# A change to a kernel

A Trainium2 kernel in raw Bass. Each change is traced through the code before it is run; then its result is given, and at the end why.

## The inputs

From the reference program:

~~~python
D_MODEL = 1024
BATCH = 1
SEQ = 1024
DEPTH = 1
N_MEM = 256
D_MIX = D_MODEL
D_A = D_MIX // 4
D_B = D_MIX // 4
D_C = D_MIX // 2
H_A = 4
H_B = 4
H_C = 4
DH_A = D_A // H_A
DH_B = D_B // H_B
DH_C = D_C // H_C
CHUNK = 128
CONV_B = 31
CONV_C = 4
CONV_F = 3
N_XHEADS = 4
DH_X = D_MODEL // N_XHEADS
D_FF = ((8 * D_MODEL // 3 + 255) // 256) * 256
D_IN = 2 * D_A + 2 * D_B + 2 * D_C + 2 * H_C
RMS_EPS = 1e-6
LN_EPS = 1e-5
CHUNK_2 = 64
D_MIX_2 = D_MODEL
SWA_HEAD_DIM = 64
SWA_HEADS = (D_MIX_2 // 2) // SWA_HEAD_DIM
SWA_KV_HEADS = 2
SWA_WIDTH = SWA_HEADS * SWA_HEAD_DIM
SWA_KV_WIDTH = SWA_KV_HEADS * SWA_HEAD_DIM
WINDOW = 128
WINDOW_CHUNKS = WINDOW // CHUNK_2
HGRN_HEAD_DIM = 128
HGRN_WIDTH = D_MIX_2 - SWA_WIDTH
HGRN_HEADS = HGRN_WIDTH // HGRN_HEAD_DIM
IN_SIZES = (SWA_WIDTH, SWA_KV_WIDTH, SWA_KV_WIDTH,
            HGRN_WIDTH, HGRN_WIDTH, HGRN_WIDTH, HGRN_WIDTH)
D_IN_2 = sum(IN_SIZES)
IN_SPLITS = [int(v) for v in np.cumsum(IN_SIZES)[:-1]]
def setup_inputs(seed=0):
    out = dict(first_inputs(seed))
    for name, value in second_inputs(seed + 1).items():
        if name != "x":
            out[name + "_2"] = value
    return out
def setup_inputs(seed=0):
    import zlib
    import numpy as np
    out = dict(_drawn_inputs(seed))
    spreads = {}
    factors = {'b_igate': 42.587,
     'ln_a_g': 8.0,
     'ln_a_b': 8.0,
     'conv_b_b': 2.668,
     'gn_b_g': 5.74,
     'gn_b_b': 4.96,
     'conv_c_b': 2.8,
     'hn_c_g': 5.831,
     'skip_c': 8.0,
     'norm_x_g': 8.0,
     'norm_mem_g': 8.0,
     'norm_ffn_g': 3.353,
     'conv_f_b': 4.245,
     'sinks_2': 64.0,
     'hgrn_lb_2': 6.256}
    for name, (base, spread) in spreads.items():
        noise = np.random.default_rng([zlib.crc32(name.encode()), seed]).standard_normal(out[name].shape)
        drawn = base * np.exp(spread * noise) if base else spread * noise
        out[name] = __import__('jax').numpy.asarray(drawn.astype(out[name].dtype))
    for name, factor in factors.items():
        out[name] = (out[name] * factor).astype(out[name].dtype)
    return out
~~~

## The kernel

This version passes the check below. Parts that the changes do not touch are left out, as marked.

~~~python
from contextlib import ExitStack
import numpy as np
import concourse.bass as bass
from concourse import mybir
F32 = mybir.dt.float32
F32R = mybir.dt.float32r
U32 = mybir.dt.uint32
ACT = mybir.ActivationFunctionType
ALU = mybir.AluOpType
AX = mybir.AxisListType.X
P = 128
T = 1024
D = 1024
KT = D // P
HALF = 512
CH = 128
NCH = T // CH
# ... lines 18 to 20 left out
NH = 4
# ... lines 22 to 29 left out
BLOCK0, PROD0 = {}, {}
# ... lines 31 to 39 left out
COL = {}
_c = 0
for _name, _n in COLS:
    COL[_name] = _c
    _c += _n
NCOLS = _c
# ... lines 46 to 60 left out
class Chain:
    def __init__(self, eng, sem):
        self.eng, self.sem, self.n, self.turn = eng, sem, 0, 0
    def link(self, ins):
        ins.then_inc(self.sem, 1)
        self.n += 1
        self.eng.wait_ge(self.sem, self.turn + self.n)
    def enter(self, i, first, per):
        self.turn, self.start, self.per = (i - first) * per, self.n, per
    def leave(self, trips):
        assert self.n - self.start == self.per, self.n - self.start
        self.n, self.turn = self.start + trips * self.per, 0
def program(nc, ap):
    ctx = ExitStack()
    with ctx:
        semaphores = {}
        def s(name):
            if name not in semaphores:
                semaphores[name] = ctx.enter_context(nc.semaphore(name))
            return semaphores[name]
# ... lines 81 to 87 left out
        ctx.enter_context(nc.sbuf_tensor("arena", [P, arena_cols], F32))
# ... lines 89 to 107 left out
        TMP = place("tmp", [P, 4, T])
        rstd = place("rstd", [P, T])
        cst = place("cst", [P, NKEPT])
        phase = place("phase", [P, 512])
        cols = place("cols", [P, NCOLS])
        small = place("small", [P, 64])
# ... lines 114 to 119 left out
        lo_free = place("lo_free", [P, 4, T], over="act_lo", offset=4 * T)
        hi_free = place("hi_free", [P, 4, T], over="act_hi", offset=4 * T)
        G = ctx.enter_context(nc.psum_tensor("products", [P, 2, T], F32))
        N = ctx.enter_context(nc.psum_tensor("others", [P, 2, T], F32))
        def const(name, n=None):
            c = CST[name]
            return cst[:, c:c + (n or 128)]
# ... lines 127 to 129 left out
        def col(name, k):
            return cols[:, COL[name] + k:COL[name] + k + 1]
        Wc = W[:, :, :].rearrange("p k (c t) -> p k c t", t=CH)
        hic = act_hi[:, :, :].rearrange("p k (c t) -> p k c t", t=CH)
        loc = act_lo[:, :, :].rearrange("p k (c t) -> p k c t", t=CH)
        hicf = hi_as_f32.rearrange("p k (c t) -> p k c t", t=CH)
        Tc = TMP[:, :, :].rearrange("p k (c t) -> p k c t", t=CH)
        flat = W[:, :, :].rearrange("p k t -> p (k t)")
        tflat = TMP[:, :, :].rearrange("p k t -> p (k t)")
        sq = [TMP[:, 0, :], TMP[:, 1, :]]
        ssum, root = TMP[:, 2, :], TMP[:, 3, :]
        ident, ones, blk = const("ident"), const("ones"), const("blk")
        rowA, rowF, rowE, rowM = (TMP[:, n, :] for n in range(4))
        wq, wk, wv, wsT = (flat[:, 20 * T + 512 * n:20 * T + 512 * n + 512] for n in range(4))
        ml = lambda n, k=1: (flat[:, 512 * n:512 * (n + k)] if n < 8 else
                             flat[:, 8 * T + 512 * (n - 8):8 * T + 512 * (n - 8 + k)])
# ... lines 146 to 150 left out
        sel = phase[:, :].rearrange("p (h t) -> p h t", h=NH)
        bsb = place("bsb", [P, 2 * P])
        arow = place("arow", [P, P])
        bsv = bsb[:, :].rearrange("p (k t) -> p k t", k=2)
        Gf = G[:, :, :].rearrange("p a t -> p (a t)")
# ... lines 156 to 169 stand in the diff
            def load(b, slot):
                sp.dma_start(w_raw[:, slot, :], ap["wstream"][b]).then_inc(s(f"weights_loaded{slot}"), 16)
            load(0, 0)
            load(1, 1)
            with sp.Fori(2, NBLOCKS - 1, 2) as b:
# ... lines 175 to 181 left out
        def _(pool):
            pool.memset(small[:, 63:64], 0.0).then_inc(s("pool_zero"), 1)
            pool.wait_ge(s("pool_zero"), 1)
            zeros = small[:, 63:64].to_broadcast([P, KT * P])
            def split(b, turn, slot, low_only=False):
                if low_only:
                    pool.wait_ge(s("kv_high"), low_only(b) + 1)
                else:
                    pool.wait_ge(s(f"weights_loaded{slot}"), 16 * (turn + 1))
                    if not isinstance(b, int) or b >= 2:
                        pool.wait_ge(s("product_quarters"), 4 * (b - 1))
                    pool.tensor_tensor(w_hi[:, slot, :], w_raw[:, slot, :], zeros, ALU.add)\
                        .then_inc(s("weights_high"), 1)
                    pool.wait_ge(s("weights_high"), b + (1 - made_elsewhere[0]))
                pool.tensor_tensor(w_lo[:, slot, :], w_raw[:, slot, :], w_hi[:, slot, :].bitcast(F32),
                                   ALU.subtract).then_inc(s("weights_split"), 1)
            made_elsewhere = [0]
            def split_blocks(first, end, low_only=False):
                with pool.Fori(0, (end - first) // 2) as i:
                    for j in range(2):
                        split(i * 2 + (first + j), i + (first + j) // 2, (first + j) % 2, low_only)
                if (end - first) % 2:
                    split(end - 1, (end - 1) // 2, (end - 1) % 2, low_only)
                if low_only:
                    made_elsewhere[0] += end - first
            split(0, 0, 0)
            split(1, 0, 1)
# ... lines 209 to 214 left out
        def _(pe):
            def room(p):
                if not isinstance(p, int) or p >= 2:
                    pe.wait_ge(s("evacuated"), p - 1)
# ... lines 219 to 286 left out
            def gmlp():
                pe.wait_ge(s("ln_out"), 2)
                pe.wait_ge(s("evacuated"), PROD0["out1"])
# ... lines 290 to 349 left out
            def cross(x):
# ... lines 351 to 360 left out
                def chunk(c, slot, ahead=True):
# ... lines 362 to 369 left out
                    for k in range(KT):
                        for m in range(2):
                            last = pe.matmul(G[:, 0, k * P:(k + 1) * P], values[:, m, k * P:(k + 1) * P],
                                             pT[:, 2 * (k // 2) + m, :], start=(m == 0), stop=(m == 1))
                    last.then_inc(s("xa_out"), 1)
                pe.wait_ge(s("evacuated"), PROD0["xo" + x])
                scores(0, 0)
                scores(1, 1)
                with pe.Fori(0, (NCH - 2) // 2) as i:
                    for n in range(2):
                        chunk(i * 2 + n, n)
                chunk(NCH - 2, 0, False)
                chunk(NCH - 1, 1, False)
            def ffn(name):
                b, p = BLOCK0[name], PROD0[name]
# ... lines 385 to 389 left out
                def down(b, p, par, c):
                    for j in range(2):
                        pe.wait_ge(s("weights_split"), b + (j + 1))
                        for o in range(4):
# ... lines 394 to 397 left out
                            for k in range(2):
                                w = slice((2 * o + k) * P, (2 * o + k + 1) * P)
                                for h in range(2):
                                    t = slice(h * HALF, (h + 1) * HALF)
                                    for i, (a, x) in enumerate(((w_hi, g_hi), (w_hi, g_lo), (w_lo, g_hi))):
                                        last = pe.matmul(G[:, ps, t], a[:, ws, w], x[:, k, t],
                                                         start=(k == 0 and i == 0), stop=(k == 1 and i == 2))
                            last.then_inc(s("product_quarters"), 1)
                up(b, p, (b, p), norm_sums(name), name)
                with pe.Fori(1, FC) as c:
# ... lines 408 to 467 stand in the diff
                                      skip_group_check=True)
# ... lines 469 to 476 stand in the diff
            standardize("cf", [(blk, [W[:, 2, :]]), (blk, [W[:, 3, :]])], ("cb_done", [1, 2]))
            standardize("ln", [(ones, [W[:, 10, :], W[:, 11, :]])], ("gelus", [4]))
            gmlp()
            mlstm()
            standardize("hn", [(ones, [W[:, 4 + n, :]]) for n in range(4)], ("ml_h", [8] * 4))
            pe.wait_ge(s("y1_lo"), 8)
            gemm("out1", 8, None, after_two=memory_sums("1"))
            def attention(x):
                gemm("k" + x, 8, "m" + x, m_hi, m_lo, MEM)
                value_gemm("v" + x)
                gemm("q" + x, 8, "q" + x, after_two=norm_sums("q" + x))
                cross(x)
                pe.wait_ge(s("xa_o_lo"), NCH + 1 + XA0[x])
                gemm("xo" + x, 8, None)
            attention("1")
# ... lines 492 to 499 stand in the diff
            pe.wait_ge(s("sw_o_lo"), NCH + 1)
            gemm("out2", 8, None, after_two=memory_sums("2"))
            norm_sums("pm")()
            attention("2")
# ... lines 504 to 507 left out
        def _(act):
            chain = Chain(act, s("act_chain"))
            def apart():
                act.wait_ge(s("consts"), 32)
# ... lines 512 to 517 left out
            def roots(name, n=1, scale=1.0 / D, out=None):
                act.wait_ge(*(norm("token_sums", name, 1, 1) if name in NORMS else (s(name + "_token_sums"), n)))
                log = root if out is None else out
                chain.link(act.activation(log, N[:, 0, :], ACT.Ln, bias=epsc[:, 0:1], scale=scale))
                act.activation(rstd[:, :] if out is None else out, log, ACT.Exp, scale=-0.5)\
                   .then_inc(s("roots" if name in NORMS else name + "_root"), 1)
            def weights_high(x, n):
# ... lines 525 to 527 left out
                act.activation(w_hi[:, b % 2, :], w_raw[:, b % 2, :], ACT.Copy).then_inc(s("kv_high"), 1)
# ... lines 529 to 535 left out
            def standardize(name, jobs, div, affine):
                done = 0
                for n, tiles in enumerate(jobs):
# ... lines 539 to 543 left out
                    act.activation(W[:, 0, :], W[:, 0, :], ACT.Exp, scale=-0.5).then_inc(s("std_root"), 1)
# ... lines 545 to 574 left out
            act.activation(rowE[0:NH, :], rowE[0:NH, :], ACT.Ln, bias=1.0).then_inc(s("row_log"), 1)
            for n in range(2):
                act.wait_ge(s("evacuated"), E0 + 4 + n)
# ... lines 578 to 581 left out
            for n in range(4):
                act.wait_ge(s("evacuated"), E0 + 10 + n)
                act.activation(W[:, 8 + n, :], W[:, 8 + n, :], ACT.Gelu).then_inc(s("gelus"), 1)
            for n in range(4):
                act.wait_ge(s("evacuated"), E0 + 14 + n)
# ... lines 587 to 590 left out
            act.wait_ge(s("evacuated"), PROD0["out1"])
            act.wait_ge(s("cf_out"), 2)
            for n in range(2):
                act.activation(act_hi[:, 2 + n, :], W[:, 2 + n, :], ACT.Copy).then_inc(s("y1_hi"), 1)
# ... lines 595 to 599 left out
            for n in range(2):
                act.activation(W[:, 2 + n, :], G[:, n, :], ACT.Copy).then_inc(s("gm_tokens"), 1)
            for n in range(2):
                act.wait_ge(s("gm_y"), n + 1)
                act.activation(act_hi[:, n, :], W[:, n, :], ACT.Copy).then_inc(s("y1_hi"), 1)
# ... lines 605 to 607 left out
            with act.Fori(0, NCH) as c:
                act.wait_ge(s("ml_kept"), c + 1)
                apart()
                act.activation(xvs, Wc[:, 16:20, c, :], ACT.Copy).then_inc(s("ml_stage"), 1)
                act.activation(xcs, Wc[:, 4:8, c, :], ACT.Copy).then_inc(s("ml_stage"), 1)
                act.activation(arow[0:NH, :], rowAc[:, c, :], ACT.Copy).then_inc(s("ml_stage"), 1)
                act.wait_ge(s("ml_proj"), c + 1)
                act.activation(qT, Gb[0], ACT.Copy, scale=float(P) ** -0.5).then_inc(s("ml_qkv"), 1)
                act.activation(kT, Gb[1], ACT.Copy).then_inc(s("ml_qkv"), 1)
                act.activation(vt[:, :, 0:P], Gb[3], ACT.Copy).then_inc(s("ml_qkv"), 1)
                act.wait_ge(s("ml_spread"), c + 1)
                act.activation(winter, Nb[2], ACT.Exp).then_inc(s("ml_exp"), 1)
                act.wait_ge(s("ml_bounded"), c + 1)
                act.activation(Wt, Et, ACT.Exp).then_inc(s("ml_exp"), 1)
                act.activation(emm, Nb[3], ACT.Exp).then_inc(s("ml_exp"), 1)
                act.wait_ge(s("ml_num"), c + 1)
                act.activation(dn, Gb[1], ACT.Abs).then_inc(s("ml_den"), 1)
# ... lines 625 to 627 left out
            for n in range(4):
                act.wait_ge(s("ml_y"), n + 1)
                act.activation(act_hi[:, 4 + n, :], W[:, 4 + n, :], ACT.Copy).then_inc(s("y1_hi"), 1)
            act.wait_ge(s("y1_lo"), 8)
            def memory(x):
                mem = flat[:, 20 * T:22 * T]
                act.wait_ge(s(x + "_mem_in"), 16)
                act.activation(flat[:, 12 * T:14 * T], mem, ACT.Square).then_inc(s(x + "_mem_sq"), 1)
                act.wait_ge(s(x + "_mem_sums"), 1)
                chain.link(act.activation(W[:, 14, 0:MEM], N[:, 1, 0:MEM], ACT.Ln, bias=epsc[:, 0:1], scale=1.0 / D))
                act.activation(W[:, 14, 0:MEM], W[:, 14, 0:MEM], ACT.Exp, scale=-0.5).then_inc(s(x + "_mem_root"), 1)
# ... lines 639 to 642 left out
            def cross(x):
                qs = [TMP[:, n, :].rearrange("p (k t) -> p k t", k=KT) for n in (0, 3)]
                score_slots = [Nf[:, 0:T], G[:, 1, :]]
                pr, pT = TMP[:, 1, :], TMP[:, 2, :]
                queries_c = queries.rearrange("p k (c t) -> p k c t", t=CH)
                def stage(c, slot):
                    act.activation(qs[slot], queries_c[:, :, c, :], ACT.Copy).then_inc(s("xa_q_staged"), 1)
                def exps(c, slot):
                    act.wait_ge(s("xa_negmax"), c + 1 + XA0[x])
                    for h in range(NH):
                        last = act.activation(pr[:, h * MEM:(h + 1) * MEM], score_slots[slot][:, h * MEM:(h + 1) * MEM],
                                              ACT.Exp, bias=small[:, 4 + 12 * slot + h:5 + 12 * slot + h],
                                              accum_out=small[:, 8 + h:9 + h])
                    last.then_inc(s("xa_exps"), 1)
                def chunk(c, slot, ahead=2):
# ... lines 658 to 660 left out
                    act.activation(pT, N[:, 1, :], ACT.Copy).then_inc(s("xa_pT"), 1)
# ... lines 662 to 667 left out
                act.wait_ge(s("evacuated"), PROD0["xo" + x])
# ... lines 669 to 676 left out
            def ffn(name, two_tile_function):
                def hidden(c):
# ... lines 679 to 687 left out
                    for j in range(2):
                        act.wait_ge(s("ff_hidden"), 2 * c + j + 1 + FF0[name])
                        act.activation(g_hi[:, j, :], W[:, 16 + j, :], ACT.Copy).then_inc(s("ff_g_hi"), 1)
                hidden(0)
                with act.Fori(1, FC) as c:
                    hidden(c)
            ev = lambda name: (lambda k: (s("evacuated"), PROD0[name] + k + 1))
# ... lines 695 to 701 left out
            split_high("q1", h_tile, "x1", lambda k: (s("evacuated"), PROD0["k1"]), lambda k: weights_high("1", k))
# ... lines 703 to 707 left out
            split_high("ffn1", h_tile, "ffn1", lambda k: (s("evacuated"), PROD0["ffn1"]))
            roots("ffn1")
            ffn("ffn1", ACT.Gelu)
            last_tile = lambda k: (s("evacuated"), PROD0["z2"] - KT + k + 1)
# ... lines 712 to 723 left out
            for n in range(22):
                if n < 4 or 12 <= n < 16 or 4 <= n < 8:
                    act.wait_ge(s("evacuated"), PROD0["z2"] + n + 1)
                    act.activation(W[:, n, :], W[:, n, :], ACT.Sigmoid if 4 <= n < 8 else ACT.Silu)\
                       .then_inc(s("z2_act"), 1)
                if n == 7:
# ... lines 730 to 787 stand in the diff
                roots("hr", n + 1, 1.0 / P, W[:, 17, :])
                act.wait_ge(s("hr_y"), n + 1)
                act.activation(act_hi[:, 4 + n, :], W[:, n, :], ACT.Copy).then_inc(s("y2_hi"), 1)
            act.wait_ge(s("y2_lo"), 4)
            act.wait_ge(s("parked"), 16 * KT)
# ... lines 793 to 807 left out
            post("pm", "q2", "x2", ev("out2"), lambda k: weights_high("2", k))
# ... lines 809 to 815 left out
            squares("pf", y_tile, lambda k: (s("evacuated"), PROD0["ffn2"] + 12 * FC - KT + k + 1))
# ... lines 817 to 822 left out
        def _(dve):
            chain = Chain(dve, s("dve_chain"))
            link = chain.link
            def product(name, j, width=None):
                dve.wait_ge(s("product_quarters"), 4 * (j + (BLOCK0[name] + 1)) if not isinstance(j, int) else
# ... lines 828 to 830 left out
            def sums(name, k):
                dve.wait_ge(*norm("squares", name, k + 1))
                if k:
                    dve.wait_ge(*norm("squares_summed", name, k))
                    dve.tensor_tensor(ssum, ssum, sq[k % 2], ALU.add).then_inc(s("squares_summed"), 1)
# ... lines 836 to 839 left out
            def split_low(name, k, src, gain):
                dve.wait_ge(*operand_count("operand_hi", name, k + 1))
                dve.scalar_tensor_tensor(act_lo[:, k, :], src(k), col(gain, k), hi_as_f32[:, k, :], ALU.mult,
                                         ALU.subtract).then_inc(s("operand_lo"), 1)
            def low(name, k, tile, hi_count):
                dve.wait_ge(s(name + "_hi"), hi_count)
                dve.tensor_tensor(act_lo[:, k, :], tile, hi_as_f32[:, k, :], ALU.subtract).then_inc(s(name + "_lo"), 1)
# ... lines 847 to 870 left out
            def evacuate(j, dst):
                product("z1", j)
                dve.tensor_tensor(dst, slot("z1", j), rstd[:, :], ALU.mult).then_inc(s("evacuated"), 1)
# ... lines 874 to 887 left out
            dve.tensor_tensor(rowA, slot("z1", 0), rstd[:, :], ALU.mult).then_inc(s("evacuated"), 1)
            dve.wait_ge(s("evacuated"), 1)
# ... lines 890 to 922 left out
            dve.wait_ge(s("evacuated"), 9)
# ... lines 924 to 943 left out
            dve.tensor_tensor(wsT.rearrange("p (h t) -> p h t", h=NH), wsT.rearrange("p (h t) -> p h t", h=NH),
                              W[:, 0:1, 0:P].to_broadcast([P, NH, P]), ALU.mult).then_inc(s("ws_masked"), 1)
# ... lines 946 to 960 left out
            mask = const("ml_mask").rearrange("p (a t) -> p a t", a=1).to_broadcast([P, NH, P])
            with dve.Fori(0, NCH) as c:
                chain.enter(c, 0, 2)
                dve.wait_ge(s("ml_spread"), c + 1)
                dve.tensor_tensor(Et, Nb[0], mask, ALU.min).then_inc(s("ml_bounded"), 1)
# ... lines 966 to 973 left out
                dve.tensor_tensor(Pm, Nb[1], Wt, ALU.mult).then_inc(s("ml_weighted"), 1)
# ... lines 975 to 978 left out
                dve.tensor_tensor(Wc[:, 4:8, c, :], Gb[0], dn, ALU.mult).then_inc(s("ml_h"), 1)
# ... lines 980 to 985 left out
            dve.wait_ge(s("ml_h"), NCH)
            dve.wait_ge(s("ml_kept"), NCH + 1)
# ... lines 988 to 997 left out
            def memory(x):
# ... lines 999 to 1004 left out
                for k in range(KT):
                    dve.wait_ge(s(x + "_mem_hi"), k + 1)
                    dve.scalar_tensor_tensor(m_lo[:, k, :], m3[:, k, :], col("mem" + x, k), m_hi[:, k, :].bitcast(F32),
                                             ALU.mult, ALU.subtract).then_inc(s("mem_lo"), 1)
            def key(x, n):
                product("k" + x, n)
                dve.tensor_copy(keys[:, n, :], slot("k" + x, n)[:, 0:MEM]).then_inc(s("evacuated"), 1)
            def value(x, g):
                dve.wait_ge(s("product_quarters"), 4 * (BLOCK0["v" + x] + 4 * (g + 1)))
                dve.tensor_copy(values[:, :, g * HALF:(g + 1) * HALF], slot("v" + x, g).rearrange("p (m f) -> p m f", m=2))\
                   .then_inc(s("evacuated"), 1)
            def query_tiles(x):
                with dve.Fori(0, KT // 2) as n:
                    for j in range(2):
                        product("q" + x, n * 2 + j)
                        dve.scalar_tensor_tensor(queries[:, n * 2 + j, :], slot("q" + x, j), float(D // NH) ** -0.5,
                                                 rstd[:, :], ALU.mult, ALU.mult).then_inc(s("evacuated"), 1)
            def cross(x):
                score_slots = [Nf[:, 0:T], G[:, 1, :]]
                pr = TMP[:, 1, :].rearrange("p (h m) -> p h m", h=NH)
# ... lines 1025 to 1035 left out
                def low_part(c):
                    dve.wait_ge(s("xa_o_hi"), c + 1 + XA0[x])
                    dve.tensor_tensor(loc[:, :, c, :], G[:, 0, :].rearrange("p (k t) -> p k t", k=KT), hicf[:, :, c, :],
                                      ALU.subtract).then_inc(s("xa_o_lo"), 1)
# ... lines 1040 to 1052 left out
            def ffn(name, target, conv_tiles):
                cf = cols[:, COL["cf"]:COL["cf"] + 4 * FT].rearrange("p (c j) -> p c j", j=8)
                def hidden(c):
                    static = isinstance(c, int)
                    for j in range(4):
                        dve.wait_ge(s("product_quarters"), 24 * c + 4 * (BLOCK0[name] + 1 + j) if static
                                    else c * 24 + 4 * (BLOCK0[name] - 1 + j))
                        dve.tensor_tensor(TMP[:, j, :], slot(name, j), rstd[:, :], ALU.mult).then_inc(s("evacuated"), 1)
                        if j < 2:
                            dve.wait_ge(s("evacuated"), c * 12 + (PROD0[name] + j + 1) if static
# ... lines 1063 to 1072 left out
                    for j in range(2):
                        dve.wait_ge(s("evacuated"), c * 12 + (PROD0[name] + j + 3) if static
# ... lines 1075 to 1083 left out
                def add_down(c):
                    for o in range(KT):
                        first = 4 * (BLOCK0[name] + 8) + o + 1
                        dve.wait_ge(s("product_quarters"), c * 24 + (first - 24))
                        dve.tensor_tensor(target(o), target(o), slot(name, 4 + o), ALU.add).then_inc(s("evacuated"), 1)
# ... lines 1089 to 1098 left out
            def last_down(name, target, norm):
                for o in range(KT):
                    dve.wait_ge(s("product_quarters"), 4 * (BLOCK0[name] + 6 * FC - 2) + o + 1)
                    dve.tensor_tensor(target(o), target(o), slot(name, o), ALU.add).then_inc(s("evacuated"), 1)
# ... lines 1103 to 1105 left out
            def to_tiles(name, norm, target, add, loaded=None):
                for j in range(KT):
# ... lines 1108 to 1114 left out
                    ins.then_inc(s("evacuated"), 1)
# ... lines 1116 to 1137 left out
            for k in range(KT):
                dve.scalar_tensor_tensor(W[:, k, :], W[:, k, :], col("final", k), rstd[:, :], ALU.mult, ALU.mult)\
# ... lines 1140 to 1147 left out
            for j in range(22):
                product("z2", j)
                dve.tensor_tensor(W[:, j, :], slot("z2", j), rstd[:, :], ALU.mult).then_inc(s("evacuated"), 1)
                if j == 8:
                    lb = cols[:, COL["lb"]:COL["lb"] + 8]
                    link(dve.tensor_tensor(small[:, 48:52], lb[:, 4:8], lb[:, 0:4], ALU.subtract))
                    dve.sem_inc(s("lb_diff"), 1)
                    dve.wait_ge(s("lb_exp"), 1)
                    link(dve.tensor_scalar(small[:, 48:52], small[:, 48:52], 1.0, None, ALU.add))
                    link(dve.reciprocal(small[:, 48:52], small[:, 48:52]))
                    link(dve.tensor_scalar(small[:, 52:56], small[:, 48:52], -1.0, 1.0, ALU.mult, ALU.add))
                if 8 < j <= 12:
                    n = j - 9
# ... lines 1161 to 1220 stand in the diff
                        dve.wait_ge(s("hg_S"), 2 * c + 2)
                    for h in range(NH):
                        last = dve.scalar_tensor_tensor(S[:, h, :], S[:, h, :], Eb[:, h, 64 * sub + 63:64 * sub + 64],
# ... lines 1224 to 1230 stand in the diff
                link(dve.scalar_tensor_tensor(W[:, n, :], W[:, n, :], col("onorm", 0), W[:, 17, :], ALU.mult, ALU.mult))
                dve.tensor_tensor(W[:, n, :], W[:, n, :], W[:, 12 + n, :], ALU.mult).then_inc(s("hr_y"), 1)
                dve.wait_ge(s("hr_y"), n + 1)
                low("y2", 4 + n, W[:, n, :], n + 1)
            def post(name, nxt, post_gain, gain, loaded=None, beside=None):
                have_rstd(name)
                for k in range(KT):
                    if loaded:
                        dve.wait_ge(*loaded(k))
                    link(dve.scalar_tensor_tensor(root, W[:, 8 + k, :], col(post_gain, k), rstd[:, :], ALU.mult, ALU.mult))
                    dve.tensor_tensor(W[:, k, :], W[:, k, :], root, ALU.add).then_inc(s(name + "_h"), 1)
# ... lines 1242 to 1251 left out
            to_tiles("out2", "pm", y_tile, False)
# ... lines 1253 to 1267 left out
def packed_values(w):
    return w.reshape(4, 2, P, 2, HALF).transpose(3, 0, 2, 1, 4).reshape(KT, P, KT * P)
# ... lines 1270 to 1354 left out
~~~

## The check

Each version is built for the chip and then run in the instruction-level simulator with its race detector on. The run must end, and the outputs must be finite and agree with the reference within bounds. A version can fail by a data race, a semaphore race, a deadlock, NaN or inf, wrong values, a read of memory that it has not written, or a refusal by the build. The simulator fills memory that was never written with NaN and refuses most reads of bytes that still belong to an earlier tile.

## Change 1, to the kernel above

~~~diff
--- before.py
+++ after.py
@@ -156,14 +156,20 @@
         Nf = N[:, :, :].rearrange("p a t -> p (a t)")
         Gb = [heads(Gf[:, 512 * n:512 * n + 512]) for n in range(4)]
         Nb = [heads(Nf[:, 512 * n:512 * n + 512]) for n in range(4)]
-        hg_names = "lf b D1 E1 E1n Eb D2 E2 Q1 Q2 K1 K2 vs vtok k2tok AT S".split()
+        hg_names = "b D1 Q1 K1 Eb K2 Q2 S lf vs vtok k2tok AT".split()
         def hg(names):
             out = []
             for name in names.split():
                 n = hg_names.index(name)
-                v = flat[:, 16 * T + 512 * n:16 * T + 512 * n + 512] if n < 12 else tflat[:, 512 * (n - 12):512 * (n - 11)]
+                v = (tflat[:, 512 * n:512 * n + 512] if n < 8 else
+                     hi_free[:, n // 2 - 3, 512 * (n % 2):512 * (n % 2) + 512] if n < 12 else rstd[:, 0:512])
                 out.append(heads(v))
             return out
+        sw_q = hi_free[:, 0, 0:512].rearrange("p (k t) -> p k t", k=4)
+        sw_kv = hi_free[:, 0, 512:1024].rearrange("p (a t) -> p a t", a=2)
+        sw_v = hi_free[:, 3, 0:256]
+        sw_pT = lo_free[:, 0:2, :].rearrange("p a t -> p (a t)")
+        sw_pr = lo_free[:, 2:4, :].rearrange("p a t -> p (a t)")
         block = ctx.enter_context(nc.Block())
         @block.sync
         def _(sp):
@@ -408,60 +414,39 @@
                     up(c * 6 + (b - 2), c * 12 + (p - 8), (b, p))
                     down(c * 6 + (b + 2), c * 12 + (p - 4), (b, p), c - 1)
                 down(b + 6 * FC - 2, p + 12 * FC - 8, (b, p), FC - 1)
-            def windowed():
-                qst = hi_free[:, 0, 0:512].rearrange("p (k t) -> p k t", k=4)
-                kst = hi_free[:, 0, 512:768]
-                vst = hi_free[:, 0, 768:1024]
-                vtk = hi_free[:, 3, 0:256]
-                pr = hi_free[:, 1:3, :].rearrange("p a t -> p (a t)")
-                pTs = lo_free[:, 0:2, :].rearrange("p a t -> p (a t)")
+            def mixer2():
+                Q1, Q2, K1, K2, vs, AT, vtok, k2tok, S = hg("Q1 Q2 K1 K2 vs AT vtok k2tok S")
                 pe.wait_ge(s("evacuated"), PROD0["out2"])
+                pe.wait_ge(s("hg_init"), 1)
                 with pe.Fori(0, NCH) as c:
                     pe.wait_ge(s("sw_staged"), 4 * c + 4)
                     pe.wait_ge(s("sw_o_lo"), c + 1)
+                    pe.wait_ge(s("hg_kept"), c + 1)
                     for g in range(2):
                         for i in range(4):
                             n = 4 * g + i
-                            last = pe.matmul(Nf[:, n * 256:(n + 1) * 256], qst[64 * g:64 * g + 64, i, :],
-                                             kst[64 * g:64 * g + 64, :], start=True, stop=True)
+                            last = pe.matmul(Nf[:, n * 256:(n + 1) * 256], sw_q[64 * g:64 * g + 64, i, :],
+                                             sw_kv[64 * g:64 * g + 64, 0, :], start=True, stop=True)
                     last.then_inc(s("sw_scores"), 1)
                     for n in range(2):
-                        last = pe.transpose(G[:, 1, n * P:(n + 1) * P], vst[:, n * P:(n + 1) * P], ident)
+                        last = pe.transpose(Gb[3][:, n, :], sw_kv[:, 1, n * P:(n + 1) * P], ident)
                     last.then_inc(s("sw_v_turned"), 1)
-                    pe.wait_ge(s("sw_v"), c + 1)
-                    pe.wait_ge(s("sw_probs"), c + 1)
-                    for n in range(16):
-                        last = pe.transpose(Gf[:, n * P:(n + 1) * P], pr[:, n * P:(n + 1) * P], ident)
-                    last.then_inc(s("sw_turned"), 1)
-                    pe.wait_ge(s("sw_pT"), 2 * c + 2)
-                    for g in range(2):
-                        for i in range(4):
-                            n = 4 * g + i
-                            for m in range(2):
-                                last = pe.matmul(Nf[64 * g:64 * g + 64, i * P:(i + 1) * P],
-                                                 vtk[:, m * P + 64 * g:m * P + 64 * g + 64],
-                                                 pTs[:, (2 * n + m) * P:(2 * n + m + 1) * P], start=(m == 0), stop=(m == 1))
-                    last.then_inc(s("sw_pv"), 1)
-            def hgrn():
-                Q1, Q2, K1, K2, vs, AT, vtok, k2tok, S = hg("Q1 Q2 K1 K2 vs AT vtok k2tok S")
-                pe.wait_ge(s("hg_init"), 1)
-                with pe.Fori(0, NCH) as c:
                     pe.wait_ge(s("hg_qk"), 4 * c + 4)
                     pe.wait_ge(s("hg_v"), c + 1)
                     for h in range(NH):
-                        last = pe.matmul(Nb[0][:, h, :], K1[:, h, :], Q1[:, h, :], start=True, stop=True)
+                        last = pe.matmul(Gb[0][:, h, :], K1[:, h, :], Q1[:, h, :], start=True, stop=True)
                     last.then_inc(s("hg_scores"), 1)
                     for h in range(NH):
-                        pe.transpose(Gb[0][:, h, :], vs[:, h, :], ident)
+                        pe.transpose(Gb[1][:, h, :], vs[:, h, :], ident)
                     for h in range(NH):
-                        last = pe.transpose(Gb[1][:, h, :], K2[:, h, :], ident)
+                        last = pe.transpose(Gb[2][:, h, :], K2[:, h, :], ident)
                     last.then_inc(s("hg_turned"), 1)
+                    pe.wait_ge(s("sw_negmax"), c + 1)
                     pe.wait_ge(s("hg_masked"), c + 1)
                     pe.wait_ge(s("hg_tokens"), 2 * c + 2)
-                    pe.wait_ge(s("hg_kept"), c + 1)
                     for h in range(NH):
                         pe.matmul(Nb[1][:, h, :], vtok[:, h, :], AT[:, h, :], start=(h == 0), stop=False, skip_group_check=True)
-                    for sub in range(2):
+                    def inter(sub):
                         r = slice(64 * sub, 64 * sub + 64)
                         for h in range(NH):
                             pe.matmul(Nb[1][:, h, r], S[:, h, :], Q2[:, h, r], start=False, stop=(sub == 1 and h == 3),
@@ -469,8 +454,23 @@
                         for h in range(NH):
                             last = pe.matmul(Nb[2 + sub][:, h, :], k2tok[r, h, :], vtok[r, h, :], start=True, stop=True)
                         last.then_inc(s("hg_update"), 1)
-                        if sub == 0:
-                            pe.wait_ge(s("hg_S"), 2 * c + 2)
+                    inter(0)
+                    pe.wait_ge(s("sw_v"), c + 1)
+                    pe.wait_ge(s("sw_probs"), c + 1)
+                    for n in range(16):
+                        last = pe.transpose(Gf[:, n * P:(n + 1) * P], sw_pr[:, n * P:(n + 1) * P], ident)
+                    last.then_inc(s("sw_turned"), 1)
+                    pe.wait_ge(s("hg_S"), 2 * c + 2)
+                    inter(1)
+                    pe.wait_ge(s("sw_pT"), 2 * c + 2)
+                    for g in range(2):
+                        for i in range(4):
+                            n = 4 * g + i
+                            for m in range(2):
+                                last = pe.matmul(Nf[64 * g:64 * g + 64, i * P:(i + 1) * P],
+                                                 sw_v[:, m * P + 64 * g:m * P + 64 * g + 64],
+                                                 sw_pT[:, (2 * n + m) * P:(2 * n + m + 1) * P], start=(m == 0), stop=(m == 1))
+                    last.then_inc(s("sw_pv"), 1)
                     pe.wait_ge(s("hg_S"), 2 * c + 3)
             pe.wait_ge(s("consts"), 32)
             gemm("z1", 17, "z1", after_two=norm_sums("z1"))
@@ -492,8 +492,9 @@
             ffn("ffn1")
             norm_sums("final")()
             gemm("z2", 22, "z2", after_two=norm_sums("z2"))
-            windowed()
-            hgrn()
+            mixer2()
+            pe.wait_ge(s("sw_o_lo"), NCH + 1)
+            pe.wait_ge(s("hg_kept"), NCH + 1)
             for n in range(4):
                 token_sums("hr", "hr_sq", n + 1, W[:, 16, :])
             pe.wait_ge(s("y2_lo"), 4)
@@ -730,58 +731,47 @@
                     act.wait_ge(s("lb_diff"), 1)
                     act.activation(small[:, 48:52], small[:, 48:52], ACT.Exp).then_inc(s("lb_exp"), 1)
             act.wait_ge(s("evacuated"), PROD0["out2"])
-            qst = hi_free[:, 0, 0:512].rearrange("p (k t) -> p k t", k=4)
-            kv = hi_free[:, 0, 512:1024].rearrange("p (a t) -> p a t", a=2)
-            vtk = hi_free[:, 3, 0:256]
-            pr = hi_free[:, 1:3, :].rearrange("p a t -> p (a t)")
-            pTs = lo_free[:, 0:2, :].rearrange("p a t -> p (a t)")
-            ssb = lo_free[:, 2:4, :].rearrange("p a t -> p (a t)")
-            def windowed(c):
-                if not isinstance(c, int):
-                    act.wait_ge(s("sw_v_turned"), c)
-                    act.wait_ge(s("sw_scores"), c)
-                    apart()
-                act.activation(qst, Wc[:, 16:20, c, :], ACT.Copy).then_inc(s("sw_staged"), 1)
-                if isinstance(c, int):
-                    act.activation(kv[:, :, 0:P], Wc[:, 20:22, c, :], ACT.Copy).then_inc(s("sw_staged"), 1)
-                else:
-                    act.activation(kv[:, :, 0:P], Wc[:, 20:22, c - 1, :], ACT.Copy).then_inc(s("sw_staged"), 1)
-                act.activation(kv[:, 0, P:2 * P], Wc[:, 20, c, :], ACT.Copy).then_inc(s("sw_staged"), 1)
-                act.activation(kv[:, 1, P:2 * P], Wc[:, 21, c, :], ACT.Copy).then_inc(s("sw_staged"), 1)
-                act.wait_ge(s("sw_v_turned"), c + 1)
-                act.activation(vtk, G[:, 1, 0:256], ACT.Copy).then_inc(s("sw_v"), 1)
-                act.wait_ge(s("sw_negmax"), c + 1)
-                for n in range(8):
-                    last = act.activation(pr[:, n * 256:(n + 1) * 256], ssb[:, n * 256:(n + 1) * 256], ACT.Exp,
-                                          bias=small[:, 8 + n:9 + n], accum_out=small[:, 16 + n:17 + n])
-                act.activation(small[:, 24:32], small[:, 32:40], ACT.Exp).then_inc(s("sw_exps"), 1)
-                act.wait_ge(s("sw_turned"), c + 1)
-                for n in range(2):
-                    act.activation(pTs[:, n * T:(n + 1) * T], G[:, n, :], ACT.Copy).then_inc(s("sw_pT"), 1)
-                act.wait_ge(s("sw_pv"), c + 1)
-                apart()
-                act.activation(hic[:, 0:4, c, :], Nb[0], ACT.Copy).then_inc(s("sw_o_hi"), 1)
-            windowed(0)
-            with act.Fori(1, NCH) as c:
-                windowed(c)
-            lf, b_, D1, E1, E1n, Eb, D2, E2, vs, vtok, k2tok = hg("lf b D1 E1 E1n Eb D2 E2 vs vtok k2tok")
-            act.wait_ge(s("sw_o_lo"), NCH + 1)
-            act.wait_ge(s("hg_f"), 4)
-            with act.Fori(0, NCH) as c:
+            lf, b_, D1, E1, E1n, Eb, K2, vs, vtok, k2tok = hg("lf b D1 Q1 K1 Eb K2 vs vtok k2tok")
+            def stage_window(c):
+                act.activation(sw_q, Wc[:, 16:20, c, :], ACT.Copy).then_inc(s("sw_staged"), 1)
+                before = c if isinstance(c, int) and c == 0 else c - 1
+                act.activation(sw_kv[:, :, 0:P], Wc[:, 20:22, before, :], ACT.Copy).then_inc(s("sw_staged"), 1)
+                act.activation(sw_kv[:, 0, P:2 * P], Wc[:, 20, c, :], ACT.Copy).then_inc(s("sw_staged"), 1)
+                act.activation(sw_kv[:, 1, P:2 * P], Wc[:, 21, c, :], ACT.Copy).then_inc(s("sw_staged"), 1)
+            def mixer2(c, ahead=True):
                 act.wait_ge(s("hg_kept"), c + 1)
                 act.wait_ge(s("hg_S"), 2 * c + 1)
                 apart()
                 act.activation(lf, Wc[:, 4:8, c, :], ACT.Ln).then_inc(s("hg_log"), 1)
                 act.activation(vs, Wc[:, 8:12, c, :], ACT.Copy).then_inc(s("hg_v"), 1)
+                act.wait_ge(s("sw_v_turned"), c + 1)
+                act.activation(sw_v, Gf[:, 3 * HALF:3 * HALF + 256], ACT.Copy).then_inc(s("sw_v"), 1)
                 act.wait_ge(s("hg_d"), 2 * c + 1)
                 act.activation(E1, D1, ACT.Exp).then_inc(s("hg_exp"), 1)
                 act.activation(E1n, D1, ACT.Exp, scale=-1.0).then_inc(s("hg_exp"), 1)
                 act.activation(Eb, b_, ACT.Exp).then_inc(s("hg_exp"), 1)
                 act.wait_ge(s("hg_d"), 2 * c + 2)
-                act.activation(E2, D2, ACT.Exp).then_inc(s("hg_exp"), 1)
+                act.activation(K2, K2, ACT.Exp).then_inc(s("hg_exp"), 1)
+                act.wait_ge(s("sw_negmax"), c + 1)
+                for n in range(8):
+                    act.activation(sw_pr[:, n * 256:(n + 1) * 256], sw_pr[:, n * 256:(n + 1) * 256], ACT.Exp,
+                                   bias=small[:, 8 + n:9 + n], accum_out=small[:, 16 + n:17 + n])
+                act.activation(small[:, 24:32], small[:, 32:40], ACT.Exp).then_inc(s("sw_exps"), 1)
                 act.wait_ge(s("hg_turned"), c + 1)
-                act.activation(vtok, Gb[0], ACT.Copy).then_inc(s("hg_tokens"), 1)
-                act.activation(k2tok, Gb[1], ACT.Copy).then_inc(s("hg_tokens"), 1)
+                act.activation(vtok, Gb[1], ACT.Copy).then_inc(s("hg_tokens"), 1)
+                act.activation(k2tok, Gb[2], ACT.Copy).then_inc(s("hg_tokens"), 1)
+                if ahead:
+                    stage_window(c + 1)
+                act.wait_ge(s("sw_turned"), c + 1)
+                for n in range(2):
+                    act.activation(sw_pT[:, n * T:(n + 1) * T], G[:, n, :], ACT.Copy).then_inc(s("sw_pT"), 1)
+                act.wait_ge(s("sw_pv"), c + 1)
+                apart()
+                act.activation(hic[:, 0:4, c, :], Nb[0], ACT.Copy).then_inc(s("sw_o_hi"), 1)
+            stage_window(0)
+            with act.Fori(0, NCH - 1) as c:
+                mixer2(c)
+            mixer2(NCH - 1, False)
             for n in range(4):
                 act.wait_ge(s("hg_kept"), NCH + 1)
                 act.activation(W[:, 16, :], W[:, n, :], ACT.Square).then_inc(s("hr_sq"), 1)
@@ -1161,60 +1151,50 @@
                     dve.wait_ge(s("z2_act"), 4 + n + 1)
                     dve.tensor_scalar(W[:, 4 + n, :], W[:, 4 + n, :], small[:, 52 + n:53 + n], small[:, 48 + n:49 + n],
                                       ALU.mult, ALU.add).then_inc(s("hg_f"), 1)
-            pr = hi_free[:, 1:3, :].rearrange("p a t -> p (a t)").rearrange("p (h m) -> p h m", m=256)
-            ssb = lo_free[:, 2:4, :].rearrange("p a t -> p (a t)").rearrange("p (h m) -> p h m", m=256)
+            sinks = cols[:, COL["sinks"]:COL["sinks"] + 8]
+            pr = sw_pr.rearrange("p (h m) -> p h m", m=256)
             s3 = Nf.rearrange("p (h m) -> p h m", m=256)
-            def windowed(c):
-                mask = const("swa_first" if isinstance(c, int) else "swa_rest", 256).rearrange("p (a t) -> p a t", a=1)
-                dve.wait_ge(s("sw_scores"), c + 1)
-                link(dve.scalar_tensor_tensor(ssb, s3, 0.125, mask.to_broadcast([P, 8, 256]), ALU.mult, ALU.min))
-                link(dve.tensor_reduce(small[:, 0:8], ssb, AX, ALU.max))
-                link(dve.tensor_tensor(small[:, 0:8], small[:, 0:8], cols[:, COL["sinks"]:COL["sinks"] + 8], ALU.max))
-                link(dve.tensor_tensor(small[:, 32:40], cols[:, COL["sinks"]:COL["sinks"] + 8], small[:, 0:8],
-                                       ALU.subtract))
-                dve.tensor_scalar(small[:, 8:16], small[:, 0:8], -1.0, None, ALU.mult).then_inc(s("sw_negmax"), 1)
-                dve.wait_ge(s("sw_exps"), c + 1)
-                link(dve.tensor_tensor(small[:, 16:24], small[:, 16:24], small[:, 24:32], ALU.add))
-                link(dve.reciprocal(small[:, 16:24], small[:, 16:24]))
-                dve.tensor_tensor(pr, pr, small[:, 16:24].rearrange("p (h m) -> p h m", m=1).to_broadcast([P, 8, 256]),
-                                  ALU.mult).then_inc(s("sw_probs"), 1)
-                dve.wait_ge(s("sw_o_hi"), c + 1)
-                dve.tensor_tensor(loc[:, 0:4, c, :], Nb[0], hicf[:, 0:4, c, :], ALU.subtract).then_inc(s("sw_o_lo"), 1)
-            windowed(0)
-            with dve.Fori(1, NCH) as c:
-                chain.enter(c, 1, 6)
-                windowed(c)
-            chain.leave(NCH - 1)
-            Q1, Q2, K1, K2, AT, S, lf, b_, D1, D2, E1, E1n, Eb, E2 = hg("Q1 Q2 K1 K2 AT S lf b D1 D2 E1 E1n Eb E2")
+            Q1, Q2, K1, K2, AT, S, lf, b_, D1, Eb = hg("Q1 Q2 K1 K2 AT S lf b D1 Eb")
             qscale = float(P) ** -0.5
-            dve.wait_ge(s("sw_o_lo"), NCH + 1)
+            dve.wait_ge(s("evacuated"), PROD0["out2"])
             link(dve.memset(AT, 0.0))
             link(dve.memset(S, 0.0))
             dve.sem_inc(s("hg_init"), 1)
             dve.wait_ge(s("phase2_in"), 16)
             hmask = const("hg_mask").bitcast(U32).rearrange("p (a t) -> p a t", a=1).to_broadcast([P, NH, P])
             halves = lambda v: v.rearrange("p h (a t) -> p (h a) t", t=64)
-            with dve.Fori(0, NCH) as c:
-                chain.enter(c, 0, 1)
+            def mixer2(c):
                 dve.wait_ge(s("hg_log"), c + 1)
                 link(dve.tensor_tensor_scan(b_.rearrange("p h t -> p (h t)"), phase[:, :],
                                             lf.rearrange("p h t -> p (h t)"), 0.0, ALU.mult, ALU.add))
                 dve.tensor_tensor(halves(D1), halves(b_), halves(b_)[:, :, 31:32].to_broadcast([P, 8, 64]), ALU.subtract)\
                    .then_inc(s("hg_d"), 1)
-                dve.tensor_tensor(halves(D2), halves(b_)[:, :, 63:64].to_broadcast([P, 8, 64]), halves(b_), ALU.subtract)\
+                dve.tensor_tensor(halves(K2), halves(b_)[:, :, 63:64].to_broadcast([P, 8, 64]), halves(b_), ALU.subtract)\
                    .then_inc(s("hg_d"), 1)
+                mask = const("swa_first" if isinstance(c, int) else "swa_rest", 256).rearrange("p (a t) -> p a t", a=1)
+                dve.wait_ge(s("sw_scores"), c + 1)
+                link(dve.scalar_tensor_tensor(pr, s3, 0.125, mask.to_broadcast([P, 8, 256]), ALU.mult, ALU.min))
+                link(dve.tensor_reduce(small[:, 0:8], pr, AX, ALU.max))
+                link(dve.tensor_tensor(small[:, 0:8], small[:, 0:8], sinks, ALU.max))
+                link(dve.tensor_tensor(small[:, 32:40], sinks, small[:, 0:8], ALU.subtract))
+                dve.tensor_scalar(small[:, 8:16], small[:, 0:8], -1.0, None, ALU.mult).then_inc(s("sw_negmax"), 1)
                 q_, f_ = Wc[:, 0:4, c, :], Wc[:, 4:8, c, :]
                 dve.wait_ge(s("hg_exp"), 4 * c + 1)
-                dve.scalar_tensor_tensor(Q1, q_, qscale, E1, ALU.mult, ALU.mult).then_inc(s("hg_qk"), 1)
+                dve.scalar_tensor_tensor(Q1, q_, qscale, Q1, ALU.mult, ALU.mult).then_inc(s("hg_qk"), 1)
                 dve.wait_ge(s("hg_exp"), 4 * c + 2)
-                dve.scalar_tensor_tensor(K1, f_, 1.0, E1n, ALU.subtract, ALU.mult, reverse0=True).then_inc(s("hg_qk"), 1)
+                dve.scalar_tensor_tensor(K1, f_, 1.0, K1, ALU.subtract, ALU.mult, reverse0=True).then_inc(s("hg_qk"), 1)
                 dve.wait_ge(s("hg_exp"), 4 * c + 3)
                 dve.scalar_tensor_tensor(Q2, q_, qscale, Eb, ALU.mult, ALU.mult).then_inc(s("hg_qk"), 1)
                 dve.wait_ge(s("hg_exp"), 4 * c + 4)
-                dve.scalar_tensor_tensor(K2, f_, 1.0, E2, ALU.subtract, ALU.mult, reverse0=True).then_inc(s("hg_qk"), 1)
+                dve.scalar_tensor_tensor(K2, f_, 1.0, K2, ALU.subtract, ALU.mult, reverse0=True).then_inc(s("hg_qk"), 1)
+                dve.wait_ge(s("sw_exps"), c + 1)
+                link(dve.tensor_tensor(small[:, 16:24], small[:, 16:24], small[:, 24:32], ALU.add))
+                link(dve.reciprocal(small[:, 16:24], small[:, 16:24]))
+                dve.tensor_tensor(pr, pr, small[:, 16:24].rearrange("p (h m) -> p h m", m=1).to_broadcast([P, 8, 256]),
+                                  ALU.mult).then_inc(s("sw_probs"), 1)
                 dve.wait_ge(s("hg_scores"), c + 1)
                 dve.memset(small[:, 60:61], 0.0)
-                dve.copy_predicated(AT, hmask, Nb[0]).then_inc(s("hg_masked"), 1)
+                dve.copy_predicated(AT, hmask, Gb[0]).then_inc(s("hg_masked"), 1)
                 for sub in range(2):
                     dve.wait_ge(s("hg_update"), 2 * c + (sub + 1))
                     if sub:
@@ -1224,7 +1204,14 @@
                                                         Nb[2 + sub][:, h, :], ALU.mult, ALU.add)
                     last.then_inc(s("hg_S"), 1)
                 dve.tensor_scalar(Wc[:, 0:4, c, :], Nb[1], 1.0, None, ALU.mult).then_inc(s("hg_kept"), 1)
-            chain.leave(NCH)
+                dve.wait_ge(s("sw_o_hi"), c + 1)
+                dve.tensor_tensor(loc[:, 0:4, c, :], Nb[0], hicf[:, 0:4, c, :], ALU.subtract).then_inc(s("sw_o_lo"), 1)
+            mixer2(0)
+            with dve.Fori(1, NCH) as c:
+                chain.enter(c, 1, 7)
+                mixer2(c)
+            chain.leave(NCH - 1)
+            dve.wait_ge(s("sw_o_lo"), NCH + 1)
             dve.wait_ge(s("hg_kept"), NCH + 1)
             for n in range(4):
                 dve.wait_ge(s("hr_root"), n + 1)
~~~

### Trace

1. Hunks in order.
- Names: `hg` now has 13 entries. Eight sit in TMP, four in `hi_free` tiles 1-2, and AT in `rstd[:, 0:512]`. `sw_q`, `sw_kv` and `sw_v` are in `hi_free` 0 and 3; `sw_pT` and `sw_pr` are in `lo_free` 0:2 and 2:4.
- PE: `windowed` and `hgrn` become one loop `mixer2`. HGRN scores and turns move to Gb[0..2], window values to Gb[3].
- PE driver: two final waits, on `sw_o_lo` and `hg_kept`.
- ACT: one `mixer2`, with `stage_window(c + 1)` issued ahead. The waits on `hg_f` and on the end of the window phase go.
- DVE: one `mixer2`. Scores go straight to `pr`, exps are in place, and the chain has 7 links per trip.

2. Do the buffers overlap? TMP: b 0, D1 512, Q1 1024, K1 1536, Eb 2048, K2 2560, Q2 3072, S 3584 to 4096, exactly 4*T. For n = 8, 9, 10, 11, `n // 2 - 3` gives 1, 1, 2, 2, with halves 0, 1, 0, 1. Tile 0 holds `sw_q` (512) and `sw_kv` (2 × 256). `hi_free` starts at act_hi tile 4, while `hic[:, 0:4]` writes tiles 0-3; `loc` does likewise. Disjoint, and no arena space is added.

3. Are the old owners finished? DVE waits `evacuated` at `PROD0["out2"]` before the AT and S memsets. The last z2 evacuation, reading `rstd`, is then complete, and with it the PE reads of act_hi and act_lo. ACT has the same wait before `stage_window(0)`. Within the trips only `copy_predicated` writes AT, so AT's zeros survive all trips. Ownership is clean.

4. The lost `act.wait_ge(s("hg_f"), 4)`: can Ln read an unfinished W[:, 4:8]? The `hg_f` writes are issued for j = 9 to 12 on DVE. ACT waits the evacuation of j = 21, a later instruction of that engine. The Trainium skill's TensorE page calls DVE a strict FIFO, and its VectorE page says a held next op starts after the pipe empties, which is no data-visibility fence. Nine full-width evacuations lie between. The increment read is on a later instruction than the write; the code relies on the same order elsewhere, where `last.then_inc` covers four S updates.

5. PSUM, trip c. Scores fill N banks 0-3. `Gb[3]` takes values, Gb[0] scores, Gb[1] vs, Gb[2] K2. Meanwhile DVE reads all of N and ACT reads Gb[3]: different banks from the PE's writes. Does PE overwrite N too early? `pe.wait_ge(s("sw_negmax"), c + 1)` precedes the first Nb[1] write, and the linked reduction behind that increment has followed the `s3` read. Closed.

6. The 16 transposes over Gf: Gb[0] is freed by `hg_masked`, Gb[1] and Gb[2] by `hg_tokens` 2c+2, Gb[3] by `sw_v` c+1. All are waited. During them DVE reads Nb[2], which PE is not writing. `inter(1)` writes Nb[1] and Nb[3] after `hg_S` 2c+2. PV writes Nb[0] while DVE reads Nb[3] and Nb[1]; ACT reads Nb[0] only after `sw_pv`, DVE only after `sw_o_hi`. Next trip N is rewritten after `hg_S` 2c+3, `sw_o_lo` c+2 and `hg_kept` c+2, and G after `sw_pT` 2c+2. No shared bank.

7. Accumulation: Nb[1] opens with start only at h == 0. Later heads find cleared bits and overwrite; both `inter` calls add. No start falls in that bank between them: transposes go to G, updates to Nb[2] and Nb[3], and PV, with its own starts, to Nb[0]. The zero region is one bank, so the sum is kept. For row tiles, update 0 uses Nb[2] and update 1 Nb[3]; window scores of g = 0 use banks 0-1 and g = 1 banks 2-3.

8. Can the three engines deadlock, c = 0? Staging has given `sw_staged` 4. PE issues scores and values without DVE's current work. ACT passes Ln, vs and `sw_v`; DVE scans on `hg_log` 1, gives `hg_d` 1 and 2, takes scores, gives `sw_negmax`. ACT gives `hg_exp` 1 to 4, then `sw_exps`. DVE gives `hg_qk` 4, `sw_probs`, then waits `hg_scores`. PE turns, ACT gives `hg_tokens` 2, PE runs inter(0), giving `hg_update` 1. DVE raises `hg_S` to 2, PE transposes and passes `hg_S` 2, then inter(1). DVE gives `hg_S` 3 and `hg_kept` 2. ACT stages chunk 1, copies pT, PE does PV, ACT gives `sw_o_hi`, DVE `sw_o_lo` 2. The base count of 1 on `hg_S`, `hg_kept` and `sw_o_lo` is set on left-out lines, and the old waits used the same offsets. Trip 4 scales alike: `sw_staged` needs 20, supplied in trip 3. Trip 7 is static with `ahead` False and needs 32, from trip 6. No cycle.

9. Does early staging overwrite a live `sw_q` or `sw_kv`? ACT has waited `sw_v_turned` c+1 and `sw_negmax` c+1, the latter behind DVE's `sw_scores` wait, before it writes. Both PE readers are done. `before` is c for trip 0, otherwise one less; for the argument c + 1 it is c, the previous chunk. DVE's static trip uses `swa_first`, the others `swa_rest`. Right values.

10. Aliases. ACT writes exp(D1) into Q1 and exp(-D1) into K1: the previous PE scores finished before ACT's `hg_turned` c. DVE then multiplies in place after `hg_exp` 4c+1 and 4c+2. K2 holds the difference, ACT exps it after `hg_d` 2c+2, DVE finishes it after 4c+4, and PE reads after `hg_qk` 4c+4. Eb is rewritten only after `hg_kept` c+1, past both S updates. Q2 was last read by inter(1), which DVE knew complete through `hg_update`. vtok and k2tok follow `hg_S` 2c+1. AT follows the prior `hg_kept`. Each holds.

11. `sw_pr`: DVE writes it, four more links pass, ACT exps in place after `sw_negmax`, DVE scales after `sw_exps`, PE transposes after `sw_probs`. The next write comes after `sw_o_hi`, behind ACT's `sw_turned` wait. `sw_pT` and `sw_v` are rewritten after the preceding `sw_pv`. Closed.

12. Chain: scan 1, scores 2, reduce 3, max 4, subtract 5, add 6, reciprocal 7; `chain.enter(c, 1, 7)` agrees, and `leave(NCH - 1)` covers seven trips.

13. Tail: PE waits 9 on `sw_o_lo` and `hg_kept` before token sums use N. DVE waits both before `low("y2", ...)` writes `lo_free`. ACT writes W[:, 16] after its staging reads and `hg_kept` 9, and act_hi 4+n after `sw_pv` of the last trip.

14. Legality: each DVE instruction has at most one PSUM tensor (`s3`, Gb[0], Nb[x]); all start at partition 0; PE outputs stay within one bank. GpSimd is not involved.

15. Forecast: no fault found. The riskiest new access is Ln on W[:, 4:8] without `hg_f`, closed by `act.wait_ge(s("evacuated"), PROD0["out2"])`. Some risk remains in left-out lines, such as the initial increments and the phase2 load.

Verdict before the run: it passes the check (chance of passing: 85 in 100).

### Result

The version passed the check.

## Why change 1 passed

A near version failed with a data race:

~~~text
PsumBankConflict: PSUM bank conflict (core 0): PE WRITE(others) and the earlier DVE READ(others) both use PSUM bank 4, partitions 0-31, and nothing orders them: the earlier instruction is DVE instruction #896 and engine PE is only synchronized with DVE instructions through #895.
Prior Instruction I-6915 : DVE TensorTensor out=[dt.float32r@act_lo_50_set:R[DVE_tmp_6918][[8192, 128], [1024, 4], [1, 128]]] in=[dt.float32@others_set:[[2048, 128], [1, 512]], dt.float32@act_hi_49_set:R[DVE_tmp_6916][[8192, 128], [1024, 4], [1, 128]]] op=AluOpType.subtract  update:S[sw_o_lo]++1
[cut]
~~~

From that version to this one:

~~~diff
--- before.py
+++ after.py
@@ -494,4 +494,6 @@
             gemm("z2", 22, "z2", after_two=norm_sums("z2"))
             mixer2()
+            pe.wait_ge(s("sw_o_lo"), NCH + 1)
+            pe.wait_ge(s("hg_kept"), NCH + 1)
             for n in range(4):
                 token_sums("hr", "hr_sq", n + 1, W[:, 16, :])
~~~

The easiest place to break was the handover of N after the last trip. At a trip's head, `pe.wait_ge(s("sw_o_lo"), c + 1)` keeps PE behind the previous trip's subtraction. Trip 7 has no successor, and PE's last wait in it is `hg_S` 2c+3 = 17. DVE raises that before the `hg_kept` copy of Nb[1] and before the `sw_o_lo` subtraction reading Nb[0]. The code then sends token sums to N.

The passing version adds `pe.wait_ge(s("sw_o_lo"), NCH + 1)`: 9, the value after eight subtractions on a base of 1. The base is set on left-out lines, but the loop's first wait needs it.

The near version lacks this line. Its message pairs a PE write of `others`, bank 4, with DVE #896, whose `update:S[sw_o_lo]++1` identifies the subtraction. PE was synchronized only through #895, likely the `hg_kept` copy: ACT squares after `hg_kept` 9, and `hr_sq` likely passes that on. The added `hg_kept` wait is then likely redundant; neither wait was run alone.

The message supplies the deciding rule: PE and DVE may not use one PSUM bank and the same partitions unordered. The Trainium skill's PSUM page says the same per bank and quadrant.

On a chip. No chip run of this version is shown, and a pass in the simulator leaves that open.

The trace in hindsight. The forecast was right. Step 13 decided it: PE waits 9 on `sw_o_lo` and `hg_kept` before token sums use N. It did not show that the loop's last wait, `hg_S` 2c+3, leaves the subtraction uncovered.
Step 11 is false: "four more links pass". After the score write come three more, the reduce, max and subtract; four counts the write's own link.
Step 15 ranked Ln without `hg_f` as riskiest; the near run shows the tail of N was a real exposure. The pass settles that Ln order in the simulator only.
Step 8 rested on left-out base increments, whose value 1 the pass supports. Step 13 rested on the left-out body of `token_sums`.

To carry over. When two phases are merged into one loop, list the last trip's reads of each PSUM bank on other engines and check that the code after the loop waits for the last of them, since the waits at a trip's head cover only the trips before it.
